# A change to a kernel

A Trainium2 kernel in raw Bass. Each change is traced through the code before it is run; then its result is given, and at the end why.

## The inputs

From the reference program:

~~~python
D_MODEL = 1024
BATCH = 1
SEQ = 1024
DEPTH = 2
CHUNK = 64
Q_BLOCK = 128
N_MIXERS = 2
BRANCH_WIDTH = D_MODEL
IN_WIDTH = 4 * BRANCH_WIDTH
SB_HEADS = 16
SB_HEAD_DIM = BRANCH_WIDTH // SB_HEADS
DIFF_HEADS = 8
DIFF_HEAD_DIM = BRANCH_WIDTH // (2 * DIFF_HEADS)
N_DIFF_LAYERS = DEPTH // N_MIXERS
ALIBI_MAX_EXP = 8.0
RMS_EPS = 1e-6
NEG_INF = -1e30
kernel_name = "hybrid_stickbreak_diffattn_adaln_trunk"
_drawn_inputs = setup_inputs
def setup_inputs(seed: int = 0) -> dict:
    key = jax.random.key(seed)
    ks = jax.random.split(key, 12)
    d = D_MODEL
    f = jnp.float32
    x = jax.random.normal(ks[0], (BATCH, SEQ, d), f)
    c = jax.random.normal(ks[1], (BATCH, d), f)
    w_ada = jax.random.normal(ks[2], (DEPTH, d, 3 * d), f) * (0.5 * d ** -0.5)
    b_ada = jax.random.normal(ks[3], (DEPTH, 3 * d), f) * 0.01
    g_pre = 1.0 + 0.1 * jax.random.normal(ks[4], (DEPTH, d), f)
    g_post = 1.0 + 0.1 * jax.random.normal(ks[5], (DEPTH, d), f)
    w_in = jax.random.normal(ks[6], (DEPTH, d, IN_WIDTH), f) * d ** -0.5
    w_out = jax.random.normal(ks[7], (DEPTH, BRANCH_WIDTH, d), f) * BRANCH_WIDTH ** -0.5
    diff_lambda = 0.1 * jax.random.normal(ks[8], (N_DIFF_LAYERS, 4, DIFF_HEAD_DIM), f)
    diff_subln = 1.0 + 0.1 * jax.random.normal(ks[9], (N_DIFF_LAYERS, 2 * DIFF_HEAD_DIM), f)
    return {"x": x, "c": c, "w_ada": w_ada, "b_ada": b_ada, "g_pre": g_pre, "g_post": g_post,
            "w_in": w_in, "w_out": w_out, "diff_lambda": diff_lambda, "diff_subln": diff_subln}
def setup_inputs(seed=0):
    import zlib
    import numpy as np
    out = dict(_drawn_inputs(seed))
    spreads = {}
    factors = {'b_ada': 3.234}
    for name, (base, spread) in spreads.items():
        noise = np.random.default_rng([zlib.crc32(name.encode()), seed]).standard_normal(out[name].shape)
        drawn = base * np.exp(spread * noise) if base else spread * noise
        out[name] = __import__('jax').numpy.asarray(drawn.astype(out[name].dtype))
    for name, factor in factors.items():
        out[name] = (out[name] * factor).astype(out[name].dtype)
    return out
~~~

## The kernel

This version passes the check below. Parts that the changes do not touch are left out, as marked.

~~~python
import math
import concourse.bass as bass
from concourse import mybir
F32 = mybir.dt.float32
F32R = mybir.dt.float32r
BF16 = mybir.dt.bfloat16
I32 = mybir.dt.int32
ALU = mybir.AluOpType
ACT = mybir.ActivationFunctionType
AX = mybir.AxisListType
P = 128
D = 1024
S = 1024
KT = D // P
NT = S // P
HALF = 512
PAIRS = D // P
HD = 64
GW = 2 * P
NG = NT // 2
# ... lines 21 to 24 left out
DEPTH = 2
CREDIT = 32
AHEAD = NT // 2
MULS = 3
GROUP = MULS * KT
KB = 1024
def done(n):
    return CREDIT + 1 + n
# ... lines 33 to 41 left out
def schedule(z, qk, v, lag):
    steps = range(len(z))
    def end(parts, group):
        return next(s for s in steps if parts[s][1] >= (group + 1) * GROUP)
    z_end = [end(z, half) for half in range(2)]
    u_end = [end(qk, g) for g in range(4)] + [end(v, half) for half in range(2)]
    split = [0, z_end[1] + lag, u_end[1] + lag, u_end[3] + lag]
    return ([[half for half in range(2) if z_end[half] == s] for s in steps],
            [[divmod(g, 2) for g in range(6) if u_end[g] == s] for s in steps],
            [[kind for kind in range(4) if split[kind] == s] for s in steps])
def trunk(nc, x, c, w_ada, b_ada, g_pre, g_post, w_in, w_out, diff_lambda, diff_subln, out):
    base = (nc.sbuf_base + 63) // 64 * 64
    placed = {}
    def sb(name, shape, dtype, kb):
        placed[name] = nc.alloc_sbuf_tensor_at(name, shape, dtype, offset=base + int(kb * KB))
        return placed[name]
# ... lines 58 to 112 left out
    proj = [Projection(nc, m, w_in[layer], "sd"[layer]) for layer in range(DEPTH)]
    prepare(nc, m, sb, x, c, w_ada, b_ada, g_pre, g_post, diff_lambda, diff_subln, proj[0])
    outp = [OutProjection(nc, m, sb, layer) for layer in range(DEPTH)]
    stick_breaking(nc, m, proj[0], outp[0], w_out[0], w_ada, gate_rows)
    project_out(nc, m, sb, 0, outp[0], x, x1, gate_rows, proj[1])
    differential(nc, m, proj[1], outp[1], w_out[1])
    project_out(nc, m, sb, 1, outp[1], x1, out, gate_rows, None)
def prepare(nc, m, sb, x, c, w_ada, b_ada, g_pre, g_post, diff_lambda, diff_subln, proj):
# ... lines 121 to 149 left out
    with nc.Block() as block:
# ... lines 151 to 176 left out
        def _(act):
            with nc.allow_non_contiguous_dma(reason="small vectors, feature on the partition"):
                act.dma_start(cond_in[:, :], c.rearrange("b (k p) -> p (b k)", p=P)).then_inc(small_in, 16)
                for layer in range(DEPTH):
                    act.dma_start(m["ada_cols"][:, layer, :],
                                  b_ada[layer, :].rearrange("(k p) -> p k", p=P)).then_inc(small_in, 16)
                    act.dma_start(m["g_cols"][:, layer, 0:KT],
                                  g_pre[layer, :].rearrange("(k p) -> p k", p=P)).then_inc(small_in, 16)
                    act.dma_start(m["g_cols"][:, layer, KT:2 * KT],
                                  g_post[layer, :].rearrange("(k p) -> p k", p=P)).then_inc(small_in, 16)
# ... lines 187 to 297 left out
class Modulation:
    def __init__(self, nc, m, layer, tag):
        self.nc, self.m, self.layer = nc, m, layer
# ... lines 301 to 304 left out
    def columns(self, k):
        return self.m["mul_col"][self.layer][:, k:k + 1], self.m["add_col"][self.layer][:, k:k + 1]
# ... lines 307 to 334 left out
class Projection:
# ... lines 336 to 345 left out
        for kind in range(2):
# ... lines 347 to 350 left out
        for kind in range(2):
            act.wait_ge(self.loaded[kind], 16)
            self.nc.scalar.activation(self.m["w_hi"][kind][:, :, :], self.m["w_raw"][kind][:, :, :],
                                      ACT.Copy).then_inc(self.hi_done, 1)
    def first_lo(self, dve):
        for kind in range(2):
            dve.wait_ge(self.hi_done, done(kind))
            self.nc.vector.tensor_tensor(self.m["w_lo"][kind][:, :, :], self.m["w_raw"][kind][:, :, :],
                                         self.m["w_hi"][kind][:, :, :].bitcast(F32),
                                         ALU.subtract).then_inc(self.lo_done, 1)
    def load(self, sp, pair, kind):
        s = kind % 2
        sp.wait_ge(self.group_done, done(8 * pair + 2 * (kind - 2) + 1))
        sp.dma_start(self.m["w_raw"][s][:, :, :],
                     self.w_in[:, bass.ds(kind * D + pair * P, P)].rearrange("(k p) f -> p k f", p=P)
                     ).then_inc(self.loaded[s], 16)
    def split_hi(self, act, pair, kind):
        s = kind % 2
        act.wait_ge(self.loaded[s], 32 * pair + 16 * (kind // 2) + 16)
        act.wait_ge(self.group_done, done(8 * pair + 2 * (kind - 2) + 1))
        self.nc.scalar.activation(self.m["w_hi"][s][:, :, :], self.m["w_raw"][s][:, :, :],
                                  ACT.Copy).then_inc(self.hi_done, 1)
    def split_lo(self, pool, pair, kind):
        s = kind % 2
        pool.wait_ge(self.hi_done, done(4 * pair + kind))
        self.nc.gpsimd.tensor_tensor(self.m["w_lo"][s][:, :, :], self.m["w_raw"][s][:, :, :],
                                     self.m["w_hi"][s][:, :, :].bitcast(F32), ALU.subtract).then_inc(self.lo_done, 1)
    def multiply(self, pe, pair, first, last, modulation=None):
        m, nc = self.m, self.nc
        for n in range(first, last):
# ... lines 381 to 386 stand in the diff
                    pe.wait_ge(self.hi_done, done(4 * pair + kind))
                    pe.wait_ge(self.lo_done, done(4 * pair + kind))
                if kind == 0:
# ... lines 390 to 396 stand in the diff
            mm = nc.tensor.matmul(self.bank[half][:, :], w[:, k, :], h[:, k, half * HALF:(half + 1) * HALF],
                                  start=(i == 0), stop=(i == GROUP - 1))
            if i == GROUP - 1:
                mm.then_inc(self.group_done, 1)
    def keep(self, engine, pair, kind, half, pack):
        if kind == 0:
            engine.wait_ge(pack.lo_done, done(4 * pair - 1))
            engine.wait_ge(pack.hi_done, done(6 * pair - 1))
            engine.wait_ge(pack.key_lo_done, done(2 * pair - 1))
        engine.wait_ge(self.group_done, done(8 * pair + 2 * kind + half))
        dst = (self.m["uq"], self.m["uk"], self.m["uv"])[kind][:, half * HALF:(half + 1) * HALF]
        if engine is self.nc.vector:
            ins = self.nc.vector.tensor_copy(dst, self.bank[half][:, :])
        else:
            ins = self.nc.scalar.activation(dst, self.bank[half][:, :], ACT.Copy)
        ins.then_inc(self.u_done, 1)
class Packing:
    def __init__(self, nc, m, tag):
        self.nc, self.m = nc, m
        self.hi_done = nc.alloc_semaphore(f"{tag}_pack_hi_done")
        self.lo_done = nc.alloc_semaphore(f"{tag}_pack_lo_done")
        self.key_lo_done = nc.alloc_semaphore(f"{tag}_key_lo_done")
    def rows(self, h):
        return slice(HD * h, HD * h + HD), slice(HD - HD * h, 2 * HD - HD * h)
    def hi(self, act, n):
        own, other = self.rows(n % 2)
        src = self.m["uq" if n < 2 else "uk"]
        dst = self.m["q" if n < 2 else "k_hi"][n % 2]
# ... lines 425 to 446 left out
class OutProjection:
    def __init__(self, nc, m, sb, layer):
        self.nc, self.m = nc, m
        self.parked = [sb(f"o{layer}_parked{t}", [P, D], F32, 96 + 4 * t) for t in range(AHEAD)]
        self.y_hi = [sb(f"o{layer}_ahead_hi{s}", [P, KT, P], F32R, 112 + 8 * s) for s in range(2)]
        self.y_lo = [sb(f"o{layer}_ahead_lo{s}", [P, KT, P], F32R, 116 - 8 * s) for s in range(2)]
        self.bank = m["pm"][6:8]
        def sem(name):
            return nc.alloc_semaphore(f"o{layer}_{name}")
        self.weights_in = [sem(f"w_loaded{k}") for k in range(KT // 2)]
        self.weights_hi_done, self.weights_lo_done = sem("w_hi_done"), sem("w_lo_done")
        self.hi_done, self.lo_done, self.product, self.kept = sem("hi_done"), sem("lo_done"), sem("product"), sem("kept")
    def load_weights(self, sp, w_out):
        for k in range(0, KT, 2):
            sp.dma_start(self.m["wo_raw"][:, k:k + 2, :], w_out[k * P:(k + 2) * P, :]
                         .rearrange("(k p) f -> p k f", p=P)).then_inc(self.weights_in[k // 2], 16)
    def weights_hi(self, act, k):
        act.wait_ge(self.weights_in[k // 2], 16)
        self.nc.scalar.activation(self.m["wo_hi"][:, k, :], self.m["wo_raw"][:, k, :],
                                  ACT.Copy).then_inc(self.weights_hi_done, 1)
    def weights_lo(self, engine, k):
        engine.wait_ge(self.weights_hi_done, k + 1)
        engine.tensor_tensor(self.m["wo_lo"][:, k, :], self.m["wo_raw"][:, k, :], self.m["wo_hi"][:, k, :].bitcast(F32),
                             ALU.subtract).then_inc(self.weights_lo_done, 1)
    def split_hi(self, act, t):
        if t >= 2:
            act.wait_ge(self.product, done(2 * (t - 2) + 1))
        self.nc.scalar.activation(self.y_hi[t % 2][:, :, :], self.m["y"][:, :, t * P:(t + 1) * P],
                                  ACT.Copy).then_inc(self.hi_done, 1)
    def split_lo(self, dve, t):
        dve.wait_ge(self.hi_done, done(t))
        self.nc.vector.tensor_tensor(self.y_lo[t % 2][:, :, :], self.m["y"][:, :, t * P:(t + 1) * P],
                                     self.y_hi[t % 2][:, :, :].bitcast(F32), ALU.subtract).then_inc(self.lo_done, 1)
    def multiply(self, pe, first, last, proj):
# ... lines 481 to 488 stand in the diff
                    pe.wait_ge(self.lo_done, done(t))
                if t == 0:
                    pe.wait_ge(proj.sz_done, done(2 * (PAIRS - 1) + h))
                else:
                    pe.wait_ge(self.kept, 2 * (t - 1) + h + 1)
            y, w = ((self.y_hi, "wo_hi"), (self.y_hi, "wo_lo"), (self.y_lo, "wo_hi"))[part]
            mm = self.nc.tensor.matmul(self.bank[h][:, :], y[t % 2][:, k, :],
                                       self.m[w][:, k, h * HALF:(h + 1) * HALF], start=(i == 0), stop=(i == GROUP - 1))
            if i == GROUP - 1:
                mm.then_inc(self.product, 1)
    def keep(self, act, t, h):
        act.wait_ge(self.product, done(2 * t + (h if t < AHEAD - 1 else 1)))
        self.nc.scalar.activation(self.parked[t][:, h * HALF:(h + 1) * HALF], self.bank[h][:, :],
                                  ACT.Copy).then_inc(self.kept, 1)
def ahead(multiplies):
    return [[divmod(g, 2) for g in range(2 * AHEAD) if f < (g + 1) * GROUP <= l] for f, l in multiplies]
def stick_breaking(nc, m, proj, outp, w_out, w_ada, gate_rows):
    TILES = 2 * NT
    ORDER = [(t // 2 % 2, t // 4 * 2 + t % 2) for t in range(TILES)]
    CH = [len(widths(i)) for _, i in ORDER]
    CAT = [sum(CH[:t]) for t in range(TILES)]
    NCH = sum(CH)
    NB = NCH + 2
    LAG = 2
    STEPS = TILES + LAG + 1
    GROUPS = 2 * NG
    L, T, O = m["pm"][0:3], m["pm"][3:5], m["pm"][5]
# ... lines 516 to 525 left out
    MULTIPLY = shares(AHEAD * 2 * GROUP, [0] * 12 + [1] * (STEPS - 12))
# ... lines 527 to 531 left out
    o_done, part_done, y_done = sem("o_done"), sem("part_done"), sem("y_done")
# ... lines 533 to 539 left out
    modulation = Modulation(nc, m, 0, "s")
# ... lines 541 to 545 left out
    with nc.Block() as block:
        @block.sync
        def _(sp):
            for kind in range(2, 4):
                proj.load(sp, 0, kind)
            def ada(p, i):
                layer, at = (1, (3 * p + i) * P) if i < 3 else (0, 2 * D + p * P)
                sp.wait_ge(ada_summed, done(ADA * p + i - 1))
                sp.dma_start(m["ada_piece"][:, :, :], w_ada[layer, :, bass.ds(at, P)]
                             .rearrange("(k p) f -> p k f", p=P)).then_inc(ada_in, 16)
            with sp.Fori(0, PAIRS - 1) as p:
# ... lines 557 to 564 left out
            for i in range(2):
                ada(PAIRS - 1, i)
            sp.wait_ge(proj.group_done, done(8 * PAIRS - 1))
            outp.load_weights(sp, w_out)
            for i in range(2, ADA):
                ada(PAIRS - 1, i)
# ... lines 571 to 575 left out
        def _(pe):
            for q in (outp.product, proj.group_done, logits, turned, o_done, ada_done):
# ... lines 578 to 605 left out
            def values(p, g):
                h, gg = g % 2, g // 2
                pe.wait_ge(lo_done, done(NB * p + 2 + CAT[2 * g + 1] + CH[2 * g + 1] - 1))
                pe.wait_ge(summed, done(GROUPS * p + g - 1))
# ... lines 610 to 636 left out
            def pair(p, project):
                for s in range(STEPS):
# ... lines 639 to 643 left out
                    if not project:
                        outp.multiply(pe, MULTIPLY[s][0], sum(MULTIPLY[s]) // 2, proj)
# ... lines 646 to 650 left out
                    if not project:
                        outp.multiply(pe, sum(MULTIPLY[s]) // 2, MULTIPLY[s][1], proj)
            proj.multiply(pe, 0, 0, 6 * GROUP, modulation)
            with pe.Fori(0, PAIRS - 1) as p:
                pair(p, True)
            pair(PAIRS - 1, False)
# ... lines 657 to 659 left out
        def _(act):
            for q in (outp.hi_done, pack.hi_done, gates, hi_done, part_done, zsig):
# ... lines 662 to 674 left out
            def weights_hi(p, t):
                i = ORDER[t][1]
                for n, (k0, w) in enumerate(widths(i)):
                    b = 2 + CAT[t] + n
                    act.wait_ge(turned, done(NB * p + b))
                    if n == 0:
                        act.wait_ge(o_done, done(GROUPS * p + t // 2 - 1))
# ... lines 682 to 685 left out
            def other_part(p, g):
                h = g % 2
                own, other = slice(HD * h, HD * h + HD), slice(HD - HD * h, 2 * HD - HD * h)
                act.wait_ge(o_done, done(GROUPS * p + g))
                act.wait_ge(y_done, done(GROUPS * p + g - 1))
# ... lines 691 to 696 left out
            def values_hi(p):
                for b in range(2):
                    act.wait_ge(turned, done(NB * p + b))
                    act.wait_ge(o_done, done(GROUPS * p - 1))
# ... lines 701 to 710 left out
            def pair(p, project):
                for s in range(STEPS):
                    for t in () if project else AHEAD_AT[s]:
                        act.wait_ge(y_done, done(GROUPS * p + 2 * (t // 2) + 1))
                        outp.split_hi(act, t)
                    if s < TILES:
                        sigmoids(p, s)
                    if project:
                        for kind in SPLIT_AT[s]:
                            proj.split_hi(act, p + 1, kind)
                    if s == 1:
                        values_hi(p)
                    if s >= 4 and s % 2 == 0:
                        other_part(p, s // 2 - 2)
                    if LAG <= s < TILES + LAG:
                        weights_hi(p, s - LAG)
                    if s >= TILES and project:
                        for n in ((0, 1, 2, 3), (4, 5), ())[s - TILES]:
                            pack_hi(p + 1, n)
                    for half in Z_AT[s]:
                        z_gate(p, half)
                    for t, h in () if project else ahead(MULTIPLY)[s]:
                        outp.keep(act, t, h)
                    for k in () if project else range(*OUT[s]):
                        outp.weights_hi(act, k)
            modulation.scalar(act)
            for kind in range(2):
                proj.split_hi(act, 0, 2 + kind)
                for n in range(2):
                    pack_hi(0, 2 * kind + n)
            for n in range(4, 6):
                pack_hi(0, n)
# ... lines 743 to 748 stand in the diff
                      ada_kept, ada_summed, y_done):
                dve.sem_inc(q, CREDIT)
            for r in range(2):
                nc.vector.memset(m["stick"][r][:, S:S + 1], 1.0).then_inc(one_set, 1)
            modulation.vector(dve)
            def scan(p, t):
                i = ORDER[t][1]
                at = S - P * (i + 1)
                dve.wait_ge(gates, done(NCH * p + CAT[t] + CH[t] - 1))
                dve.wait_ge(weighted, done(TILES * p + t - 2))
                keep = m["b"][t % 2][:, at:S][:, ::-1]
                nc.vector.tensor_tensor_scan(m["stick"][t % 2][:, at:S][:, ::-1], keep, keep, 1.0, ALU.mult,
                                             ALU.bypass).then_inc(scanned, 1)
            def weights_lo(p, t):
                i = ORDER[t][1]
                for n, (k0, w) in enumerate(widths(i)):
                    b = 2 + CAT[t] + n
                    dve.wait_ge(hi_done, done(NB * p + b))
                    c0 = (t % 2) * P
                    js = slice(k0 // P, (k0 + w) // P)
                    nc.vector.tensor_tensor(m["wt_lo"][:, js, c0:c0 + P],
                                            T[b % 2][:, 0:w].rearrange("p (j q) -> p j q", q=P),
                                            m["wt_hi"][:, js, c0:c0 + P].bitcast(F32),
                                            ALU.subtract).then_inc(lo_done, 1)
            def add_parts(p, g):
                h, gg = g % 2, g // 2
                own = slice(HD * h, HD * h + HD)
                dve.wait_ge(part_done, done(GROUPS * p + g))
# ... lines 777 to 784 left out
                dve.wait_ge(summed, done(GROUPS * p + g))
                y = m["y"][own, :, :].rearrange("r k t -> r (k t)")[:, bass.ds(p * S + gg * GW, GW)]
                nc.vector.tensor_tensor(y, m["o_part"][own, :], y, ALU.mult).then_inc(y_done, 1)
# ... lines 788 to 797 left out
            def finish_ada():
# ... lines 799 to 806 left out
                dve.wait_ge(ada_kept, done(ADA * PAIRS - 1))
# ... lines 808 to 810 left out
                for layer in range(DEPTH):
                    cols = slice((3 * layer + 2) * KT, (3 * layer + 3) * KT)
                    link(tt(m["gate_col"][:, layer * KT:(layer + 1) * KT], ada[:, cols], g[:, layer, KT:2 * KT],
                            ALU.mult))
                dve.wait_ge(gate_turned, 1)
                dve.wait_ge(y_done, done(GROUPS * PAIRS - 1))
# ... lines 817 to 830 left out
            def pair(p, project):
                for s in range(STEPS):
                    for t in () if project else AHEAD_AT[s]:
                        outp.split_lo(dve, t)
                    if s >= 4 and s % 2 == 0:
                        add_parts(p, s // 2 - 2)
                    if LAG <= s < TILES + LAG:
                        weights_lo(p, s - LAG)
                    if s < TILES:
                        scan(p, s)
                    if s % 4 == 3 and s // 4 < ADA:
                        sum_ada(p, s // 4)
                    for half in Z_AT[s]:
                        z_gate(p, half)
                    if s == 1:
                        values_lo(p)
                    if project:
                        if s >= TILES:
                            for n in ((0, 1, 2), (3,), ())[s - TILES]:
                                pack.lo(dve, p + 1, n)
                        for kind, half in U_AT[s]:
                            keep_u(p + 1, kind, half)
                    for k in () if project else range(*OUT[s]):
                        if k % 2 == 0:
                            outp.weights_lo(dve, k)
            for kind in range(2):
                for half in range(2):
                    keep_u(0, kind, half)
            for n in range(4):
                pack.lo(dve, 0, n)
            for half in range(2):
                keep_u(0, 2, half)
# ... lines 863 to 868 stand in the diff
            for q in (weighted, ada_scaled):
                pool.sem_inc(q, CREDIT)
            pool.wait_ge(one_set, 2)
            def weigh(p, t):
                i = ORDER[t][1]
                at = S - P * (i + 1)
                pool.wait_ge(scanned, done(TILES * p + t))
                a = m["a"][ring(t)]
                nc.gpsimd.tensor_tensor(a[:, at:S], a[:, at:S], m["stick"][t % 2][:, at + 1:S + 1],
                                        ALU.mult).then_inc(weighted, 1)
            def scale_ada(p, i):
                pool.wait_ge(ada_in, 16 * (ADA * p + i) + 16)
                cond = m["cond"][:, :].rearrange("p (k o) -> p k o", o=1).broadcast_to([P, KT, P])
                nc.gpsimd.tensor_tensor(m["ada_piece"][:, :, :], m["ada_piece"][:, :, :], cond,
                                        ALU.mult).then_inc(ada_scaled, 1)
            def pair(p, project):
                for s in range(STEPS):
                    if s < TILES:
                        weigh(p, s)
                    for kind in SPLIT_AT[s] if project else ():
                        proj.split_lo(pool, p + 1, kind)
                    if s % 4 == 1 and s // 4 < ADA:
                        scale_ada(p, s // 4)
                    for k in () if project else range(*OUT[s]):
                        if k % 2:
                            outp.weights_lo(pool, k)
            modulation.gpsimd(pool)
            for kind in range(2, 4):
                proj.split_lo(pool, 0, kind)
            with pool.Fori(0, PAIRS - 1) as p:
                pair(p, True)
            pair(PAIRS - 1, False)
def differential(nc, m, proj, outp, w_out):
# ... lines 902 to 920 left out
    MULTIPLY = shares(AHEAD * 2 * GROUP, [0] * 7 + [1] * (STEPS - 7))
# ... lines 922 to 928 left out
    log_done, rs_done, normed, y_done = sem("log_done"), sem("rs_done"), sem("normed"), sem("y_done")
# ... lines 930 to 933 left out
    modulation = Modulation(nc, m, 1, "d")
# ... lines 935 to 944 left out
    with nc.Block() as block:
        @block.sync
        def _(sp):
            for kind in range(2, 4):
                proj.load(sp, 0, kind)
            with sp.Fori(0, PAIRS - 1) as p:
                for kind in range(4):
                    proj.load(sp, p + 1, kind)
            sp.wait_ge(proj.group_done, done(8 * PAIRS - 1))
            outp.load_weights(sp, w_out)
        @block.tensor
        def _(pe):
            for q in (outp.product, proj.group_done, logits, turned, o_done, sum_done):
# ... lines 958 to 979 left out
            def values(p, g):
                pe.wait_ge(lo_done, done(NB * p + 2 + BAT[2 * g + 1] + BCH[2 * g + 1] - 1))
                pe.wait_ge(log_done, done(NG * p + g - 1))
                tiles = 2 * g + 2
                for j in range(tiles):
                    c0 = P if j == tiles - 1 else 0
                    for i, (v, w) in enumerate(((0, "wt_hi"), (0, "wt_lo"), (1, "wt_hi"))):
                        mm = nc.tensor.matmul(O[:, c0:GW], m["v"][v][:, j, :], m[w][:, j, c0:GW],
                                              start=(j == 0 and i == 0), stop=(j == tiles - 1 and i == MULS - 1))
                mm.then_inc(o_done, 1)
            def sum_squares(p, g):
                pe.wait_ge(o_squared, done(NG * p + g))
                pe.wait_ge(o_kept, done(NG * p + g))
# ... lines 993 to 1007 left out
            def pair(p, project):
                for s in range(STEPS):
# ... lines 1010 to 1014 left out
                    if not project:
                        outp.multiply(pe, MULTIPLY[s][0], sum(MULTIPLY[s]) // 2, proj)
# ... lines 1017 to 1023 left out
                    if not project:
                        outp.multiply(pe, sum(MULTIPLY[s]) // 2, MULTIPLY[s][1], proj)
                    if s >= 4 and s % 2 == 0:
                        sum_squares(p, s // 2 - 2)
            proj.multiply(pe, 0, 0, 6 * GROUP, modulation)
            with pe.Fori(0, PAIRS - 1) as p:
                pair(p, True)
            pair(PAIRS - 1, False)
        @block.scalar
        def _(act):
            for q in (outp.hi_done, pack.hi_done, expd, hi_done, o_kept, o_squared, log_done, rs_done, zsig, b_scaled,
# ... lines 1035 to 1054 left out
            def weights_hi(p, t):
                for n, (k0, w) in enumerate(widths(t)):
                    b = 2 + BAT[t] + n
                    act.wait_ge(turned, done(NB * p + b))
                    if n == 0:
                        act.wait_ge(o_done, done(NG * p + t // 2 - 1))
# ... lines 1061 to 1064 left out
            def keep_output(p, g):
                act.wait_ge(o_done, done(NG * p + g))
                act.wait_ge(sum_done, done(NG * p + g - 2))
                if g == 0:
                    act.wait_ge(z_gated, done(p))
                else:
                    act.wait_ge(y_done, done(NG * p + g - 2))
                nc.scalar.activation(m["sub_sq"][g % 2][:, :], O[:, 0:GW], ACT.Square).then_inc(o_squared, 1)
                nc.scalar.activation(m["sub_o"][g % 2][:, :], O[:, 0:GW], ACT.Copy).then_inc(o_kept, 1)
            def inverse_root(p, g):
                act.wait_ge(sum_done, done(NG * p + g))
                nc.scalar.activation(m["sub_rs"][0][:, :], O[:, GW:2 * GW], ACT.Ln, scale=1.0 / P,
                                     bias=m["eps"][:, 0:1]).then_inc(log_done, 1)
                act.wait_ge(log_done, done(NG * p + g))
                act.wait_ge(normed, done(NG * p + g - 1))
                nc.scalar.activation(m["sub_rs"][1][:, :], m["sub_rs"][0][:, :], ACT.Exp,
                                     scale=-0.5).then_inc(rs_done, 1)
            def z_gate(p):
                y = m["y"][:, :, :].rearrange("r k t -> r (k t)")[:, bass.ds(p * S, S)]
                act.wait_ge(proj.sz_done, done(2 * p + 1))
                act.wait_ge(y_done, done(NG * p - 1))
                nc.scalar.activation(m["z_sig"][:, :], y, ACT.Sigmoid).then_inc(zsig, 1)
                act.preload_act_table_set("natural_log_exp_and_others")
            def values_hi(p):
                for b in range(2):
                    act.wait_ge(turned, done(NB * p + b))
                    act.wait_ge(o_done, done(NG * p - 1))
# ... lines 1092 to 1099 left out
            def pair(p, project):
                for s in range(STEPS):
                    for t in () if project else AHEAD_AT[s]:
                        act.wait_ge(y_done, done(NG * p + t // 2))
                        outp.split_hi(act, t)
                    if s >= 5 and s % 2 == 1:
                        inverse_root(p, (s - 5) // 2)
                    if 1 <= s <= NT:
                        scale_second(p, s - 1)
                    if s < NT:
                        exponentials(p, s)
                    if project:
                        for kind in SPLIT_AT[s]:
                            proj.split_hi(act, p + 1, kind)
                    if s == 1:
                        values_hi(p)
                    if s == EARLY:
                        z_gate(p)
                    if s >= 4 and s % 2 == 0:
                        keep_output(p, s // 2 - 2)
                    if LAG <= s < NT + LAG:
                        weights_hi(p, s - LAG)
                    if s >= NT and project:
                        for n in ((0, 1, 2, 3), (4, 5), ())[s - NT]:
                            pack_hi(p + 1, n)
                    for kind, half in U_AT[s] if project else ():
                        keep_u(p + 1, kind, half)
                    for t, h in () if project else ahead(MULTIPLY)[s]:
# ... lines 1128 to 1133 stand in the diff
                for half in range(2):
                    keep_u(0, kind, half)
                proj.split_hi(act, 0, 2 + kind)
                for n in range(2):
                    pack_hi(0, 2 * kind + n)
            for n in range(4, 6):
                pack_hi(0, n)
            for half in range(2):
                keep_u(0, 2, half)
            with act.Fori(0, PAIRS - 1) as p:
                pair(p, True)
            pair(PAIRS - 1, False)
        @block.vector
        def _(dve):
            for q in (outp.lo_done, proj.sz_done, z_gated, pack.lo_done, pack.key_lo_done, biased, negmax, inverse, inverse_lam,
                      weighted, lo_done, halved):
                dve.sem_inc(q, CREDIT)
            modulation.vector(dve)
            slope8 = 8.0 * 2.0 ** (-8.0 / PAIRS)
            dve.wait_ge(dist_done, 1)
            nc.vector.tensor_scalar(m["bias"][:, :], dist[:, :], -slope8, None, ALU.mult).then_inc(table, 1)
            nc.vector.tensor_scalar(m["b"][1][:, :], dist[:, :], slope8, None, ALU.mult).then_inc(table, 1)
            dve.wait_ge(table, 2)
            nc.vector.tensor_tensor(m["bias"][:, :], m["bias"][:, :], m["b"][1][:, :], ALU.min).then_inc(table, 1)
            dve.wait_ge(table, 3)
            nc.vector.memset(m["bias"][0:CHUNK, S - CHUNK:S], NEG).then_inc(table, 1)
            dve.wait_ge(table, 4)
            def add_bias(p, t):
# ... lines 1162 to 1224 left out
                                            ALU.subtract).then_inc(lo_done, 1)
            def pair(p, project):
                for s in range(STEPS):
                    for t in () if project else AHEAD_AT[s]:
                        outp.split_lo(dve, t)
                    if 1 <= s <= NT:
                        invert(p, s - 1)
                    if s < NT:
                        add_bias(p, s)
                    if 1 <= s <= NT:
                        combine(p, s - 1)
                    for half in Z_AT[s]:
                        keep_z(p, half)
                    if s == 1:
                        values_lo(p)
                    if s == EARLY + 1:
                        z_gate(p)
                    if LAG <= s < NT + LAG:
                        weights_lo(p, s - LAG)
                    if project:
                        if s >= NT:
                            for n in ((0, 1), (2, 3), ())[s - NT]:
                                pack.lo(dve, p + 1, n)
                    for k in () if project else range(*OUT[s]):
                        if k % 2 == 0:
                            outp.weights_lo(dve, k)
            for n in range(4):
                pack.lo(dve, 0, n)
# ... lines 1253 to 1258 stand in the diff
                pool.sem_inc(q, CREDIT)
            nc.gpsimd.iota(dist[:, :], pattern=[[-1, S]], base=S - P, channel_multiplier=1).then_inc(dist_done, 1)
            def norm_output(p, g):
                o = m["sub_o"][g % 2][:, :]
                pool.wait_ge(rs_done, done(NG * p + g))
                pool.wait_ge(o_kept, done(NG * p + g))
                nc.gpsimd.tensor_tensor(o, o, m["sub_rs"][1][:, :], ALU.mult).then_inc(normed, 1)
                pool.wait_ge(normed, done(NG * p + g))
                if g == 0:
                    pool.wait_ge(z_gated, done(p))
                y = m["y"][:, :, :].rearrange("r k t -> r (k t)")[:, bass.ds(p * S + g * GW, GW)]
                nc.gpsimd.tensor_tensor(y, o, y, ALU.mult).then_inc(y_done, 1)
            def pair(p, project):
                for s in range(STEPS):
                    for kind in SPLIT_AT[s] if project else ():
                        proj.split_lo(pool, p + 1, kind)
                    if s >= 5 and s % 2 == 1:
                        norm_output(p, (s - 5) // 2)
                    for k in () if project else range(*OUT[s]):
                        if k % 2:
                            outp.weights_lo(pool, k)
                norm_output(p, NG - 1)
            modulation.gpsimd(pool)
            for kind in range(2, 4):
                proj.split_lo(pool, 0, kind)
            with pool.Fori(0, PAIRS - 1) as p:
                pair(p, True)
            pair(PAIRS - 1, False)
def project_out(nc, m, sb, layer, outp, source, target, gate_rows, next_proj):
# ... lines 1288 to 1295 stand in the diff
    xn = [sb(f"o{layer}_xn{s}", [P, D], F32, 148 + 4 * s) for s in range(2)]
    st = m["stat"]
    bank = m["pm"][0:4]
    T = [m["pm"][4:6], m["pm"][6:8]]
    gate_in = sem("gate_loaded")
    loaded = [sem(f"x_loaded{s}") for s in range(2)]
    stored = [sem(f"stored{s}") for s in range(2)]
    hi_done, lo_done, product = outp.hi_done, outp.lo_done, outp.product
    squares, summed, mean_done, root_done, rstd_done = (sem("squares"), sem("summed"), sem("mean_done"),
                                                        sem("root_done"), sem("rstd_done"))
    scaled, added = sem("scaled"), sem("added")
    if next_proj:
        squares2, mean2, root2, rstd2 = sem("next_squares"), sem("next_mean"), sem("next_root"), sem("next_rstd")
        scaled2, turned, left_kept, right_kept = sem("next_scaled"), sem("turned"), sem("left_kept"), sem("right_kept")
    SQ, SUM, MEAN, ROOT, RSTD, SQ2, MEAN2, ROOT2, RSTD2 = 0, 2, 3, 4, 5, 6, 7, 8, 9
    def col(n, at):
        return st[:, 16 * (n % 2) + at:16 * (n % 2) + at + 1]
    def tokens(n):
        return (n // 2 + (AHEAD if n % 2 else 0)) * P
    def raw(n, h):
        if n % 2 == 0:
            return outp.parked[n // 2][:, h * HALF:(h + 1) * HALF]
        return bank[2 * (n // 2 % 2) + h][:, :]
    def rows(n):
        return slice(tokens(n), tokens(n) + P)
    with nc.Block() as block:
        @block.sync
        def _(sp):
            sp.dma_start(gate[:, :], gate_rows[layer:layer + 1, :].broadcast_to([P, D])).then_inc(gate_in, 16)
# ... lines 1325 to 1336 left out
        def _(act):
            if next_proj:
                act.sem_inc(next_proj.hi_done, CREDIT)
            def split(j):
                t = AHEAD + j
                if j >= 2:
                    act.wait_ge(product, done(2 * (t - 2) + 1))
                nc.scalar.activation(y_hi[j % 2][:, :, :], m["y"][:, :, t * P:(t + 1) * P], ACT.Copy).then_inc(hi_done, 1)
            def finish(n):
                if n >= 2:
                    act.wait_ge(stored[n % 2], 16 * (n // 2))
                    if next_proj:
                        act.wait_ge(scaled2, n - 1)
                for h in range(2):
                    if n % 2:
                        act.wait_ge(product, done(2 * (AHEAD + n // 2) + h))
                    nc.scalar.activation(res[n % 2][:, h * HALF:(h + 1) * HALF], raw(n, h), ACT.Square,
                                         accum_out=col(n, SQ + h)).then_inc(squares, 1)
                act.wait_ge(mean_done, n + 1)
                nc.scalar.activation(col(n, ROOT), col(n, MEAN), ACT.Sqrt).then_inc(root_done, 1)
            def renormalise(n):
                if not next_proj:
                    return
                act.wait_ge(added, n + 1)
                if n >= 2:
                    act.wait_ge(turned, n - 1)
                nc.scalar.activation(xn[n % 2][:, :], res[n % 2][:, :], ACT.Square,
                                     accum_out=col(n, SQ2)).then_inc(squares2, 1)
                act.wait_ge(mean2, n + 1)
                nc.scalar.activation(col(n, ROOT2), col(n, MEAN2), ACT.Sqrt).then_inc(root2, 1)
            def keep_left(n):
                if not next_proj:
                    return
# ... lines 1370 to 1377 stand in the diff
                finish(2 * j + 1)
                if j + 2 < FRESH:
                    split(j + 2)
                if j + 1 < FRESH:
                    finish(2 * j + 2)
                renormalise(2 * j + 1)
                keep_left(2 * j)
                if j + 1 < FRESH:
                    renormalise(2 * j + 2)
                keep_left(2 * j + 1)
            if next_proj:
                next_proj.first_hi(act)
        @block.vector
        def _(dve):
            if next_proj:
                dve.sem_inc(next_proj.lo_done, CREDIT)
            def split(j):
                t = AHEAD + j
                dve.wait_ge(hi_done, done(t))
                nc.vector.tensor_tensor(y_lo[j % 2][:, :, :], m["y"][:, :, t * P:(t + 1) * P],
                                        y_hi[j % 2][:, :, :].bitcast(F32), ALU.subtract).then_inc(lo_done, 1)
            def finish(n):
                dve.wait_ge(squares, 2 * n + 2)
                nc.vector.tensor_tensor(col(n, SUM), col(n, SQ), col(n, SQ + 1), ALU.add).then_inc(summed, 1)
                dve.wait_ge(summed, n + 1)
                nc.vector.tensor_scalar(col(n, MEAN), col(n, SUM), 1.0 / D, EPS, ALU.mult,
                                        ALU.add).then_inc(mean_done, 1)
                dve.wait_ge(root_done, n + 1)
                nc.vector.reciprocal(col(n, RSTD), col(n, ROOT)).then_inc(rstd_done, 1)
                dve.wait_ge(rstd_done, n + 1)
                for h in range(2):
                    cols = slice(h * HALF, (h + 1) * HALF)
                    nc.vector.scalar_tensor_tensor(out=res[n % 2][:, cols], in0=raw(n, h), scalar=col(n, RSTD),
                                                   in1=gate[:, cols], op0=ALU.mult, op1=ALU.mult).then_inc(scaled, 1)
            def renormalise(n):
                if not next_proj:
                    return
                dve.wait_ge(squares2, n + 1)
                nc.vector.tensor_scalar(col(n, MEAN2), col(n, SQ2), 1.0 / D, EPS, ALU.mult, ALU.add).then_inc(mean2, 1)
                dve.wait_ge(root2, n + 1)
                nc.vector.reciprocal(col(n, RSTD2), col(n, ROOT2)).then_inc(rstd2, 1)
                dve.wait_ge(rstd2, n + 1)
                nc.vector.tensor_scalar(xn[n % 2][:, :], res[n % 2][:, :], col(n, RSTD2), None,
                                        ALU.mult).then_inc(scaled2, 1)
            def keep_right(n):
                if not next_proj:
                    return
# ... lines 1425 to 1432 stand in the diff
            for j in range(FRESH):
                finish(2 * j + 1)
                if j + 2 < FRESH:
                    split(j + 2)
                if j + 1 < FRESH:
                    finish(2 * j + 2)
                renormalise(2 * j + 1)
                keep_right(2 * j)
                if j + 1 < FRESH:
                    renormalise(2 * j + 2)
                keep_right(2 * j + 1)
            if next_proj:
                next_proj.first_lo(dve)
        @block.gpsimd
        def _(pool):
            for n in range(NT):
                pool.wait_ge(scaled, 2 * n + 2)
                pool.wait_ge(loaded[n % 2], 16 * (n // 2) + 16)
                nc.gpsimd.tensor_tensor(res[n % 2][:, :], res[n % 2][:, :], xt[n % 2][:, :], ALU.add).then_inc(added, 1)
        @block.tensor
        def _(pe):
            def multiply(j):
                pe.wait_ge(lo_done, done(AHEAD + j))
                for h in range(2):
                    if j >= 2:
                        pe.wait_ge(scaled, 2 * (2 * (j - 2) + 1) + h + 1)
                    for k in range(KT):
                        for i, (y, w) in enumerate(((y_hi, "wo_hi"), (y_hi, "wo_lo"), (y_lo, "wo_hi"))):
                            mm = nc.tensor.matmul(bank[2 * (j % 2) + h][:, :], y[j % 2][:, k, :],
                                                  m[w][:, k, h * HALF:(h + 1) * HALF],
                                                  start=(k == 0 and i == 0), stop=(k == KT - 1 and i == MULS - 1))
# ... lines 1464 to 1498 left out
~~~

## The check

Each version is built for the chip and then run in the instruction-level simulator with its race detector on. The run must end, and the outputs must be finite and agree with the reference within bounds. A version can fail by a data race, a semaphore race, a deadlock, NaN or inf, wrong values, a read of memory that it has not written, or a refusal by the build. The simulator fills memory that was never written with NaN and refuses most reads of bytes that still belong to an earlier tile.

## Change 1, to the kernel above

~~~diff
--- before.py
+++ after.py
@@ -381,6 +381,10 @@
             group, i = divmod(n, GROUP)
             kind, half = divmod(group, 2)
             k, part = divmod(i, MULS)
+            if modulation and kind == 0:
+                k, j = divmod(n, 2 * MULS)
+                half, part = divmod(j, MULS)
+                i = k * MULS + part
             s = kind % 2
             if i == 0:
                 if half == 0:
@@ -390,7 +394,7 @@
                     pe.wait_ge(self.sz_done, done(2 * (pair - 1) + half))
                 else:
                     pe.wait_ge(self.u_done, done(6 * pair + 2 * (kind - 1) + half))
-            if modulation and group == 0 and part == 0:
+            if modulation and kind == 0 and part == 0:
                 modulation.ready(pe, k)
             w = (m["w_hi"], m["w_hi"], m["w_lo"])[part][s]
             h = (m["h_hi"], m["h_lo"], m["h_hi"])[part]
@@ -481,8 +485,10 @@
         for n in range(first, last):
             group, i = divmod(n, GROUP)
             t, h = divmod(group, 2)
-            k, part = divmod(i, MULS)
+            k, part = (i // 2, (0, 2)[i % 2]) if i < 2 * KT else (i - 2 * KT, 1)
             if n == 0:
+                pe.wait_ge(self.weights_hi_done, KT)
+            if n == 2 * KT:
                 pe.wait_ge(self.weights_lo_done, KT)
             if i == 0:
                 if h == 0:
@@ -743,6 +749,8 @@
             with act.Fori(0, PAIRS - 1) as p:
                 pair(p, True)
             pair(PAIRS - 1, False)
+            act.wait_ge(y_done, done(GROUPS * (PAIRS - 1) + AHEAD + 1))
+            outp.split_hi(act, AHEAD)
         @block.vector
         def _(dve):
             for q in (outp.lo_done, proj.u_done, proj.sz_done, pack.lo_done, pack.key_lo_done, scanned, lo_done, summed,
@@ -863,6 +871,7 @@
             with dve.Fori(0, PAIRS - 1) as p:
                 pair(p, True)
             pair(PAIRS - 1, False)
+            outp.split_lo(dve, AHEAD)
             finish_ada()
         @block.gpsimd
         def _(pool):
@@ -1128,6 +1137,9 @@
                         outp.keep(act, t, h)
                     for k in () if project else range(*OUT[s]):
                         outp.weights_hi(act, k)
+                if not project:
+                    act.wait_ge(y_done, done(NG * p + AHEAD // 2))
+                    outp.split_hi(act, AHEAD)
                 inverse_root(p, NG - 1)
             modulation.scalar(act)
             for kind in range(2):
@@ -1253,6 +1265,7 @@
             with dve.Fori(0, PAIRS - 1) as p:
                 pair(p, True)
             pair(PAIRS - 1, False)
+            outp.split_lo(dve, AHEAD)
         @block.gpsimd
         def _(pool):
             for q in (normed, y_done):
@@ -1288,8 +1301,8 @@
     def sem(name):
         return nc.alloc_semaphore(f"o{layer}_{name}")
     FRESH = NT - AHEAD
-    y_hi = [sb(f"o{layer}_y_hi{s}", [P, KT, P], F32R, 112 + 4 * s) for s in range(2)]
-    y_lo = [sb(f"o{layer}_y_lo{s}", [P, KT, P], F32R, 120 + 4 * s) for s in range(2)]
+    y_hi = [outp.y_hi[0], sb(f"o{layer}_y_hi", [P, KT, P], F32R, 120)]
+    y_lo = [outp.y_lo[0], sb(f"o{layer}_y_lo", [P, KT, P], F32R, 124)]
     xt = [sb(f"o{layer}_x{s}", [P, D], F32, 128 + 4 * s) for s in range(2)]
     res = [sb(f"o{layer}_res{s}", [P, D], F32, 136 + 4 * s) for s in range(2)]
     gate = sb(f"o{layer}_gate", [P, D], F32, 144)
@@ -1370,8 +1383,7 @@
                 act.wait_ge(turned, n + 1)
                 t4 = T[n % 2][0][:, :].rearrange("p (k t) -> p k t", t=P)
                 nc.scalar.activation(m["y"][:, 0:4, rows(n)], t4, ACT.Copy).then_inc(left_kept, 1)
-            for j in range(2):
-                split(j)
+            split(1)
             finish(0)
             renormalise(0)
             for j in range(FRESH):
@@ -1425,8 +1437,7 @@
                 dve.wait_ge(turned, n + 1)
                 t4 = T[n % 2][1][:, :].rearrange("p (k t) -> p k t", t=P)
                 nc.vector.tensor_copy(m["y"][:, 4:8, rows(n)], t4).then_inc(right_kept, 1)
-            for j in range(2):
-                split(j)
+            split(1)
             dve.wait_ge(gate_in, 16)
             finish(0)
             renormalise(0)
~~~

### Trace

1. The hunks in order.
 - `Projection.multiply`: with `modulation` set and `kind == 0`, `k, half, part, i` are remapped so the halves interleave. Touches `self.bank[0..1]` and `group_done`.
 - Same method: `modulation.ready(pe, k)` is now called for both halves.
 - `OutProjection.multiply`: parts 0 and 2 first, part 1 last; a `weights_hi_done` wait at n=0, the `weights_lo_done` wait moved to n=16.
 - Stick scalar queue: `split_hi(act, 4)` after the last pair, behind a `y_done` wait.
 - Stick vector queue: `split_lo(dve, 4)` before `finish_ada()`.
 - Differential scalar queue: `y_done` wait and `split_hi(act, 4)` before `inverse_root(p, NG - 1)`.
 - Differential vector queue: `split_lo(dve, 4)` at the end.
 - `project_out`: slot 0 of `y_hi`/`y_lo` becomes `outp`'s, slot 1 moves to 120/124; both `split(0)` calls vanish.

2. Projection indices. For n=0: k=0, half=0, part=0, i=0. n=3: half=1, part=0, i=0. n=5: half=1, part=2, i=2. n=6: k=1, half=0, i=3. n=44: k=7, half=0, part=2, i=23. n=47: half=1, i=23. Each half gets i from 0 to 23 once, in ascending order, with one start and one stop. `group = n // 24` is 0 or 1 for n<48, so `kind` stays 0; n=48 takes the old path. `group_done` rises for half 0 at n=44 and half 1 at n=47, which is the order the waits `done(8 * pair + 2 * kind + half)` assume.

3. Could two open groups clear each other's accumulate bits? The Trainium skill's PSUM page says a `first_mm` matmul clears its own 2 KiB bank only. The line defining `self.bank` is left out. In the passing order half 1 at pair 0 starts with only the credited `sz_done` wait (`done(-1)`=32=CREDIT), not the copy of half 0, and the outputs are [P, 512] fp32, a full bank each. Sharing one bank would already have raced with `keep`, so the halves are separate banks.

4. Waits at the new starts. n=0, half 0: `hi_done`, `lo_done` at `done(0)`, and `sz_done` at 31. n=3, half 1: `sz_done` at 32, met by the credit. Later kinds wait on `u_done` as before. Half 1 now touches its bank at n=3 instead of n=24; the first copy out of either bank still waits on `group_done`.

5. `modulation.ready` is left out. Does half 1 at k read something its wait does not cover? `ready(pe, k)` is issued immediately before part 0 of both halves. Its argument is k only, and `columns(k)` is a per-partition scalar pair for the whole of one k. The unseen body could cover less than the full 1024 tokens, but nothing printed shows a per-half stage. This remains the least visible spot. No printed line makes modulation wait on `group_done`: on the scalar and vector queues it precedes the splits and copies that do, so a cycle does not appear.

6. Output multiply indices. i=0: (k 0, part 0); i=1: (0, 2); i=15: (7, 2); i=16: (0, 1); i=23: (7, 1). All 24 pairs occur once; start and stop remain at 0 and 23. `wo_hi` is first read at n=0, after `weights_hi_done` ≥ 8; that semaphore carries no credit and gets eight ACT increments, matching `k + 1` in `weights_lo`. `wo_lo` is first read at n=16, exactly where its wait stands. The calls walk n contiguously, so 16 is met whichever share holds it. `y_lo` is read at i=1 rather than i=2, but `lo_done` is awaited at i=0 of h=0. Nothing is awaited earlier than the old n=0 wait implied, so this hunk adds no cycle.

7. Stick `split_hi(act, 4)`. It reads `y` tokens 512 to 639 for all k. `add_parts` covers 256 tokens per gg, so these are groups 4 and 5 (both heads). The wait is `done(56 + 5)` = 94 = 32 + 62 increments, reached with group 5 of pair 7. Groups 6 and 7 write tokens 768 and up, disjoint. Earlier pairs' increments come first on the same vector queue.

8. Is slot 0 free then? `y_hi[0]` is 112 to 116 and `y_lo[0]` is 116 to 120; their last user is t=2. `split_hi` waits for `product` at `done(5)`, the h=1 group of t=2. Its last matmul is i=23, and the TensorE page states that matmuls complete in program order, so all reads are over. `split_lo(2)`'s read of `y_hi[0]` precedes those matmuls through `lo_done`. `split_lo(dve, 4)` waits `hi_done` at `done(4)`, so it inherits both orders. `parked` ends at 112, and the alias of `parked[3]` with `y_lo[1]` (108 to 112) is untouched: `keep` still waits for `done(7)` there.

9. Could the added waits close a loop? In stick the ACT split is last on its queue, after `keep(3, 1)`, which already needed `product` at `done(7)`. The vector queue waits for it before `finish_ada`; ACT has by then only `y_done` of group 5, issued inside the vector pair loop. PE's gate turning follows its multiplies. It drains.

10. Differential. `y_done` at `done(28 + 2)` is group 2, tokens 512 to 767. It comes from `norm_output(p, 2)` at s=9, fed by `inverse_root(p, 2)` at s=9 on ACT, before the new wait. Group 3 needs the later `inverse_root(p, 3)`, but nothing before it asks for group 3. PE's `sum_squares(p, 3)` follows `keep_output(p, 3)`, inside the loop. The Pool write of group 3 is disjoint from the read. The new Copy writes neither `sub_rs` nor any bank.

11. `project_out` counts. On entry `hi_done` and `lo_done` stand at 37 = `done(4)`. PE's `multiply(0)` waits `lo_done` at `done(4)`: met, data in `outp` slot 0. `split(1)` brings both to 38 = `done(5)`. `split(2)` waits `product` at `done(9)`, tile 4's h=1, then overwrites slot 0; `split(3)` waits `done(11)`. No increment is missing or doubled.

12. Addresses there: slots 112, 116, 120, 124, each 4 KiB, ending where `xt` starts at 128. Slot 1 `y_hi` sits on `outp.y_hi[1]`, last read by t=3; `keep(3, 1)` on ACT waited `done(7)` before the block ended, so ACT's own order covers it. The names `o{layer}_y_hi` and `o{layer}_y_lo` are new and unique. Could `finish_ada` overwrite slot 0? Its printed writes go to `gate_col`; some lines are left out.

13. Is tile 4 of `y` overwritten too soon by `keep_left(1)`? The values were split in the earlier block, and that write follows `turned`, far later. PE can now start `multiply(0)` at once on `pm[0:2]`; the previous block's PSUM readers fed the splits or ran inside the finished block. The order between Blocks is not printed, but `lo_done` from after the vector pair adds an order.

14. Weighing: the riskiest new access is the early split of tile 4 into slot 0, closed by `act.wait_ge(self.product, done(2 * (t - 2) + 1))` and the `y_done` waits. What remains is the unseen `ready` body and the left-out parts of `finish_ada`. The forecast is a pass.

Verdict before the run: it passes the check (chance of passing: 89 in 100).

### Result

The version passed the check.

## Why change 1 passed

A near version failed with a data race:

~~~text
RaceCondition: Single-core race (core 0)
READ(y_55) without proper synchronization with prior op WRITE(y_55) which is Pool instruction #321, but this READ is only synchronized with Pool instructions through #319.
Prior Instruction I-7166 :  PL TensorTensor wait:S[d_normed]>=63 out=[dt.float32@y_55_set+7680:[[8192, 128], [1, 256]]] in=[dt.float32@sub_o0_66_set:[[256, 128], [1, 256]], dt.float32@y_55_set+7680:[[8192, 128], [1, 256]]] op=AluOpType.mult  update:S[d_y_done]++1
[cut]
~~~

From that version to this one:

~~~diff
--- before.py
+++ after.py
@@ -750,4 +750,5 @@
                 pair(p, True)
             pair(PAIRS - 1, False)
+            act.wait_ge(y_done, done(GROUPS * (PAIRS - 1) + AHEAD + 1))
             outp.split_hi(act, AHEAD)
         @block.vector
@@ -1138,4 +1139,5 @@
                         outp.weights_hi(act, k)
                 if not project:
+                    act.wait_ge(y_done, done(NG * p + AHEAD // 2))
                     outp.split_hi(act, AHEAD)
                 inverse_root(p, NG - 1)
~~~

The easiest place to break is the differential scalar queue, where `outp.split_hi(act, AHEAD)` now reads tokens 512 to 639 of `y` before the block ends. For all eight pairs those values must be final.

The last writer is Pool's `norm_output(7, 2)`. The message's offset 7680 is 7·1024 + 512 with a run of 256, and its wait `d_normed>=63` is `done(30)`, which is 33 + 30.

Without the added line, ACT's latest `y_done` wait is in `keep_output(7, 3)`: `done(NG * p + g - 2)` = `done(29)`, which covers group 1 only. This fits "only synchronized with Pool instructions through #319": #321 is group 2's write to `y`. The READ is likely this `split_hi`, as its line is cut.

`act.wait_ge(y_done, done(NG * p + AHEAD // 2))` asks for `done(30)` = 63, the increment that this write posts. It cannot hang, because `inverse_root(7, 2)` was issued at s = 9.

The stick wait differs too, but the message does not concern it. There `other_part(7, 7)` already waited for `done(62)`, beyond the added `done(61)`.

The deciding rule, from the code and the message: a reader on another engine, with no barrier between, must be ordered, by its own wait or through another engine's wait, after the last write to the bytes it reads; `split_lo(dve, AHEAD)` gets that order through `hi_done`.

The trace in hindsight. The forecast was right. Step 10 decided it: it named group 2, `done(28 + 2)`, the tokens and the feeding `inverse_root(p, 2)`, all recounted correctly.

Step 9 is false in "ACT has by then only `y_done` of group 5". `other_part(7, 7)` had already waited for `done(62)` = 95, group 6, so the stick wait of step 7, 94, adds no order.

Steps 3, 5, 12 and 13 leaned on what is not printed: the bank choice, the body of `ready`, parts of `finish_ada`, and the order between Blocks. The pass settles these for the simulator only. Nothing here was run on a chip.

To carry over. When a read of a shared buffer is moved ahead of a block's end, find the last write to exactly those bytes and check that the reader's queue has waited, itself or through another queue, for that write's count, not only for an earlier group's.
